# A change to a kernel

A Trainium2 kernel in raw Bass. Each change is traced through the code before it is run; then its result is given, and at the end why.

## The inputs

From the reference program:

~~~python
D_MODEL = 1024
BATCH = 1
SEQ = 512
DEPTH = 2
GRID_W = 64
CTX_LEN = 256
N_MIXERS = 2
N_FNET_LAYERS = (DEPTH + 1) // 2
N_RWKV_LAYERS = DEPTH // 2
N_VRES_LAYERS = N_RWKV_LAYERS - 1
FNET_GROUPS = 4
FNET_GROUP_DIM = D_MODEL // FNET_GROUPS
HEAD_SIZE = 64
N_HEADS = D_MODEL // HEAD_SIZE
D_DECAY_LORA = 64
D_AAA_LORA = 64
D_MV_LORA = 32
D_GATE_LORA = 128
N_DIRS = 2
N_EXPERTS = 16
D_EXPERT = 1024
CAPACITY_FACTOR = 2
NORM_EPS = 1e-6
LNX_EPS = 64e-5
CHUNK = 128
D_MIX = D_MODEL
GMLP_HEADS = 4
GMLP_HEAD_DIM = 64
GMLP_W = GMLP_HEADS * GMLP_HEAD_DIM
SSD_HEADS = 6
SSD_HEAD_DIM = 64
SSD_W = SSD_HEADS * SSD_HEAD_DIM
SSD_GROUPS = 2
SSD_STATE = 64
SSD_CONV = 4
SSD_XBC = SSD_W + 2 * SSD_GROUPS * SSD_STATE
MLA_HEADS = 6
MLA_NOPE = 64
MLA_ROPE = 32
MLA_V = 64
MLA_W = MLA_HEADS * MLA_V
MLA_Q_RANK = 384
MLA_KV_RANK = 256
ROPE_BASE = 10000.0
D_FF = 4 * D_MODEL
EPS = 1e-6
IN_WIDTHS = (2 * GMLP_W, SSD_W, SSD_XBC, SSD_HEADS, MLA_Q_RANK, MLA_KV_RANK, MLA_ROPE)
def setup_inputs(seed=0):
    out = dict(first_inputs(seed))
    for name, value in second_inputs(seed + 1).items():
        if name != "x":
            out[name + "_2"] = value
    return out
def setup_inputs(seed=0):
    import zlib
    import numpy as np
    out = dict(_drawn_inputs(seed))
    spreads = {}
    factors = {'ada_b': 3.055,
     'fnet_bo': 8.0,
     'rw_w1': 3.51,
     'rw_w2': 3.481,
     'rw_lnx_b': 8.0,
     'gmlp_v_norm_g_2': 8.0,
     'gmlp_b_s_2': 8.0,
     'ssd_conv_b_2': 2.832,
     'ssd_norm_g_2': 4.084,
     'mla_q_norm_g_2': 8.0,
     'mla_kv_norm_g_2': 8.0,
     'final_norm_g_2': 2.816}
    for name, (base, spread) in spreads.items():
        noise = np.random.default_rng([zlib.crc32(name.encode()), seed]).standard_normal(out[name].shape)
        drawn = base * np.exp(spread * noise) if base else spread * noise
        out[name] = __import__('jax').numpy.asarray(drawn.astype(out[name].dtype))
    for name, factor in factors.items():
        out[name] = (out[name] * factor).astype(out[name].dtype)
    return out
~~~

## The kernel

This version passes the check below. Parts that the changes do not touch are left out, as marked.

~~~python
import math
from contextlib import ExitStack
import numpy as np
import concourse.bass as bass
from concourse import mybir
F32 = mybir.dt.float32
F32R = mybir.dt.float32r
ALU = mybir.AluOpType
ACT = mybir.ActivationFunctionType
AX = mybir.AxisListType.X
P = 128
D = 1024
KT = D // P
TX, TC = 512, 256
TA = TX + TC
SEGS = ((0, TX), (TX, TC))
XSEG = ((0, TX),)
NE = 16
CAPX, CAPC = 2 * TX // NE, 2 * TC // NE
SLOT = 2048
NSLOT = 8
CH = 64
NCHX, NCHC = TX // CH, TC // CH
NCH = NCHX + NCHC
LEVELS = 6
STREAMS = ("kk", "kka0", "kka1", "kd0", "kd1", "lw0", "lw1", "v", "r", "g")
VEC_PARTS = {}
STOP = None
def vec_layout():
    off, at = 0, {}
# ... lines 31 to 35 left out
        at[name] = off
        off += n
    return at, off
VEC, NVEC = vec_layout()
def weight_plan(a):
    plan = []
    def cols(name, src, width=256):
# ... lines 43 to 103 left out
def build(nc, a, out, table):
    marks = {}
    ctx = ExitStack()
    with ctx:
        def sb(name, shape):
            return ctx.enter_context(nc.sbuf_tensor(name, shape, F32))
        def semaphore(name):
# ... lines 111 to 115 left out
        X, X_r = both("X", [P, KT, TA])
        H, H_r = both("H", [P, KT, TA])
        ring, ring_r = both("ring", [P, NSLOT, SLOT])
        vec = sb("vec", [P, NVEC])
        ident = sb("ident", [P, P])
        ones = sb("ones", [P, P])
        bones = sb("bones", [P, P])
        id64 = sb("id64", [P, 64])
        iota = sb("iota", [P, 64])
# ... lines 125 to 131 left out
        ps = ctx.enter_context(nc.psum_tensor("ps", [P, 8, 512], F32))
        dram = {s: nc.dram_tensor(f"st_{s}", (P, KT, TA), F32).ap() for s in STREAMS}
# ... lines 134 to 144 left out
        sems = {
            "T": semaphore("tensor_done"), "V": semaphore("vector_done"),
            "A": semaphore("scalar_done"), "G": semaphore("pool_done"),
            "const": semaphore("constants_loaded"), "out": semaphore("output_stored"),
        }
        for i in range(NSLOT):
            sems[f"slot{i}"] = semaphore(f"weight_slot_{i}_loaded")
        for i in range(5):
            sems[f"st{i}"] = semaphore(f"stage_tile_{i}_stored_by_pool")
            sems[f"sa{i}"] = semaphore(f"stage_tile_{i}_stored_by_scalar")
        for i in range(2):
            sems[f"ld{i}"] = semaphore(f"chunk_buffer_{i}_loaded")
        sems["aux"] = semaphore("stage_constants_loaded")
        tensor_done, vector_done, scalar_done, pool_done = (sems[e] for e in "TVAG")
        inputs_in, constants_in, output_out = sems["const"], sems["aux"], sems["out"]
        count = dict.fromkeys(sems, 0)
        waited = {}
        def did(e, ins, name=None, by=1):
            count[e] += by
            if name is not None:
                assert name not in marks, name
                marks[name] = (e, count[e])
        def at(step):
            e, v = table.get(step, ("T", 1)) if not table else table[step]
            return sems[e], v
        def later(eng, step):
            e, v = table.get(step, ("T", 1)) if not table else table[step]
            fresh = waited.get((eng.engine, e), 0) < v
            if fresh:
                waited[eng.engine, e] = v
            return fresh
        def own(eng, e):
            waited[eng.engine, e] = count[e]
            return sems[e], count[e]
        def phase(eng, e, name):
            marks[f"ph.{name}.{e}"] = (e, count[e])
            for other in "TVAG":
                if other != e and table and table[f"ph.{name}.{other}"][1] > 0:
# ... lines 183 to 186 left out
        def bank(pe, key):
            b = nbank[0] % 8
            nbank[0] += 1
            if owner[b] is not None:
# ... lines 191 to 195 left out
        def tile(eng, key):
            if later(eng, key):
                eng.wait_ge(*at(key))
            return ps[:, table["bank." + key][1] if table else 0, :]
        plan = weight_plan(a)
        place = {name: (i % NSLOT, src.shape if src is not None else None) for i, (name, src) in enumerate(plan)}
        def weight(pe, name, of=ring):
            if later(pe, "w." + name):
                pe.wait_ge(*at("w." + name))
            s, (rows, cols) = place[name]
# ... lines 206 to 239 stand in the diff
        NEXT = {"moe0": "n1", "post": "m1", "moe1": "fg", "wout0": "n30", "mlp0": "n21", "wout1": "n31", "mlp1": "end"}
        EARLY = list(NEXT.values()) if STOP is None else list(NEXT.values())[:-1]
        def residual_scalar(act, tag, segs, norm, tiles=range(KT)):
            w = sum(s[1] for s in segs)
            for m in tiles if norm in EARLY else ():
                if later(act, f"{tag}.x{m}"):
                    act.wait_ge(*at(f"{tag}.x{m}"))
                did(A_, act.activation(H[:, m, 0:w], X[:, m, 0:w], ACT.Square).then_inc(scalar_done, 1), f"{norm}.sq{m}")
        def norm_sum(dve, norm, k, w):
# ... lines 249 to 252 left out
            did(V, dve.tensor_tensor(H[:, 0, 0:w], H[:, 0, 0:w], H[:, k, 0:w], ALU.add).then_inc(vector_done, 1))
# ... lines 254 to 256 left out
        def norm_scalar(act, tag, segs, n, shift):
            w = sum(s[1] for s in segs)
            rs = small_rs
            for k in range(KT) if tag not in EARLY else ():
                did(A_, act.activation(H[:, k, 0:w], X[:, k, 0:w], ACT.Square).then_inc(scalar_done, 1), f"{tag}.sq{k}")
# ... lines 262 to 264 left out
            if shift:
                for k in range(KT):
                    if later(act, f"{tag}.g{k}"):
                        act.wait_ge(*at(f"{tag}.g{k}"))
                    for i, (s0, sn) in enumerate(segs):
                        did(A_, act.activation(H[:, k, s0:s0 + sn], H[:, k, s0:s0 + sn], ACT.Identity,
                                               bias=ada[:, shift[0] + k, i:i + 1]).then_inc(scalar_done, 1))
                    marks[f"{tag}.h{k}"] = (A_, count[A_])
        def norm_tensor(pe, tag, segs):
            if later(pe, f"{tag}.sum"):
                pe.wait_ge(*at(f"{tag}.sum"))
            for s0, sn in segs:
                b = bank(pe, f"{tag}.ss{s0}")
                did(T_, pe.matmul(b[:, 0:sn], ones[:, :], H[:, 0, s0:s0 + sn], start=True, stop=True).then_inc(tensor_done, 1), f"{tag}.ss{s0}")
        def norm_vector(dve, tag, segs, gain, shift):
# ... lines 280 to 283 left out
            for step in [f"free.{tag}.ss{s0}" for s0, _ in segs]:
                if later(dve, step):
                    dve.wait_ge(*at(step))
# ... lines 287 to 324 left out
        def ada_vector(dve, i):
# ... lines 326 to 335 left out
            for n in range(2):
                sc = ada[:, 24 * n + 8:24 * n + 16, :]
                g = vec[:, VEC["norm_g"] + 16 * i + 8 * n:VEC["norm_g"] + 16 * i + 8 * n + 8]
                did(V, dve.scalar_tensor_tensor(gsc[:, n, :, :], sc, 1.0,
                                                g.unsqueeze(2).to_broadcast([P, KT, 2]), ALU.add, ALU.mult).then_inc(vector_done, 1), f"gsc{i}.{n}")
            dve.wait_ge(*own(dve, V))
        def part(dve, i, n):
            t = tile(dve, f"ada{i}.{n}")
            o = VEC["ada_b"] + 48 * i + 12 * n
            did(V, dve.tensor_tensor(ada[:, 12 * n:12 * n + 12, :], t[:, 0:24].rearrange("p (m c) -> p m c", c=2),
                                     vec[:, o:o + 12].unsqueeze(2).to_broadcast([P, 12, 2]), ALU.add).then_inc(vector_done, 1), f"free.ada{i}.{n}")
# ... lines 347 to 451 left out
        def experts_tensor(pe, i, gather, spread):
# ... lines 453 to 495 left out
            for e in range(NE):
                xs = XS((e // 4) % 2)
                def first(nm):
# ... lines 499 to 824 left out
        def rw_vector(dve):
# ... lines 826 to 872 left out
            for m in range(KT):
# ... lines 874 to 883 left out
                else:
                    if later(dve, "s.lw1.4"):
                        dve.wait_ge(*at("s.lw1.4"))
                    if later(dve, "s.lw1.5"):
                        dve.wait_ge(*at("s.lw1.5"))
                    if later(dve, "s.lw1.6"):
                        dve.wait_ge(*at("s.lw1.6"))
                    if later(dve, "s.lw1.7"):
                        dve.wait_ge(*at("s.lw1.7"))
# ... lines 893 to 901 left out
                did(V, dve.scalar_tensor_tensor(ST[0], KS[m % 2], col("kk", m), RN, ALU.mult, ALU.mult).then_inc(vector_done, 1))
# ... lines 903 to 910 left out
        def rw_scalar(act):
            def store_decay(n):
# ... lines 913 to 915 left out
                did(f"sa{n % 4}", act.dma_start(*stored(f"lw{d}", m, n % 4, TA)).then_inc(sems[f"sa{n % 4}"], 16), f"s.lw{d}.{m}", by=16)
            def store_keys(m):
                if later(act, f"kout.{m}"):
                    act.wait_ge(*at(f"kout.{m}"))
                for s, stream in enumerate(("kk", "kka0", "kka1", "kd0", "kd1")):
                    did(f"sa{s}", act.dma_start(*stored(stream, m, s, TA)).then_inc(sems[f"sa{s}"], 16), f"s.{stream}.{m}", by=16)
# ... lines 922 to 940 left out
            for m in range(KT):
# ... lines 942 to 944 left out
                for s0, sn in SEGS:
                    t = tile(act, f"k.{m}.{s0}")
                    did(A_, act.activation(KS[m % 2][:, s0:s0 + sn], t[:, 0:sn], ACT.Copy).then_inc(scalar_done, 1), f"free.k.{m}.{s0}")
                marks[f"ks.{m}"] = (A_, count[A_])
                act.wait_ge(*own(act, A_))
                if m:
                    for step in [f"kn.{m - 1}.{s0}" for s0, _ in SEGS]:
                        if later(act, step):
                            act.wait_ge(*at(step))
                did(A_, act.activation(SQ, KS[m % 2], ACT.Square, scale=col("kk", m)).then_inc(scalar_done, 1), f"ksq.{m}")
# ... lines 955 to 966 left out
            if later(act, f"s.kd1.{KT - 1}"):
                act.wait_ge(*at(f"s.kd1.{KT - 1}"))
            if later(act, f"s.kd0.{KT - 1}"):
                act.wait_ge(*at(f"s.kd0.{KT - 1}"))
            if later(act, f"s.kka1.{KT - 1}"):
                act.wait_ge(*at(f"s.kka1.{KT - 1}"))
            if later(act, f"s.kka0.{KT - 1}"):
                act.wait_ge(*at(f"s.kka0.{KT - 1}"))
            if later(act, f"s.kk.{KT - 1}"):
                act.wait_ge(*at(f"s.kk.{KT - 1}"))
            n = 0
            for tag in ("v", "r", "g"):
                if tag == "g":
                    lora("lg", 0, ACT.Sigmoid, XSEG)
                for m in range(KT):
# ... lines 982 to 985 left out
                    for s0, sn in SEGS if tag == "v" else XSEG:
                        t = tile(act, f"{tag}.{m}.{s0}")
                        did(A_, act.activation(ST[s][:, s0:s0 + sn], t[:, 0:sn], ACT.Copy).then_inc(scalar_done, 1), f"free.{tag}.{m}.{s0}")
                    marks[f"{tag}o.{m}"] = (A_, count[A_])
                    n += 1
        def rw_pool(pool):
            def store(stream, m, s, w, after):
                if later(pool, after):
                    pool.wait_ge(*at(after))
                did(f"st{s}", pool.dma_start(*stored(stream, m, s, w)).then_inc(sems[f"st{s}"], 16), f"s.{stream}.{m}", by=16)
# ... lines 996 to 1003 left out
            for s in range(4):
                pool.wait_ge(sems[f"st{s}"], count[f"st{s}"])
            for step in [f"s.{x}.{KT - 1}" for x in ("kk", "kka0", "kka1", "kd0", "kd1")]:
                if later(pool, step):
                    pool.wait_ge(*at(step))
        LD = H[:, :, :].rearrange("p k t -> p (k t)").rearrange("p (b s n) -> p b s n", b=2, s=6)
# ... lines 1010 to 1017 left out
        BK = [take_scr(KT, 2, CH) for _ in range(2)]
        AR = [[take_scr(KT, 2, CH) for _ in range(2)],
              [X[:, :, TX + 128 * d:TX + 128 * d + 128].rearrange("p k (s t) -> p k s t", s=2) for d in range(2)]]
        def held(n, off, *dims):
            t = ring[:, place[f"hold.{n}"][0], off:off + int(np.prod(dims))]
            return t.rearrange("p (a b) -> p a b", b=dims[1])
        SC = [take_scr(NE, 128), held(0, 0, NE, 128)]
        NM4 = [take_scr(LEVELS * 8, CH), None]
        NM = [[NM4[0][:, 8 * l:8 * l + 8, :] for l in range(LEVELS)],
              [held(1 + l // 4, (l % 4) * 512, 8, CH) for l in range(LEVELS)]]
        XI, XT, GT, QB = ([take_scr(8, CH), held(3, 512 * n, 8, CH)] for n in range(4))
        BKT = [take_scr(NE, CH), held(2, 1024, NE, CH)]
        SV = [take_scr(NE, CH), held(4, 0, NE, CH)]
        ZS = [take_scr(8, CH) for _ in range(2)]
        MD = take_scr(2, 128)
        LM = take_scr(2, LEVELS * CH)
        RST = take_scr(512)
        PT = take_scr(4, 8)
        def units():
            for step in range(NCH):
                pair = []
                for d in range(2):
                    s = step - NCHC
                    if s < 0:
                        c = NCHX + (step if d == 0 else NCHC - 1 - step)
                    else:
                        c = s if d == 0 else NCHX - 1 - s
                    pair.append((2 * step + d, d, c, s >= 0, s < NCHX // 2))
                yield pair
        def rows(q):
            return slice(64 * q, 64 * q + 64)
        def odd(t, q):
            return t.rearrange("p (j q) c -> p j q c", q=2)[:, :, q, :]
        def pairs(t):
            return t[:, 0:256].rearrange("p (j c) -> p j c", c=CH)
        def chunk_streams(d, img):
# ... lines 1054 to 1084 stand in the diff
                    if later(act, f"til{u - 1}"):
                        act.wait_ge(*at(f"til{u - 1}"))
                if later(act, f"cs{u}"):
                    act.wait_ge(*at(f"cs{u}"))
                did(A_, act.activation(EM, EM, ACT.Exp).then_inc(scalar_done, 1))
                did(A_, act.activation(EN, CS, ACT.Exp, scale=-1.0).then_inc(scalar_done, 1))
                did(A_, act.activation(EP, CS, ACT.Exp).then_inc(scalar_done, 1), f"exps{u}")
            steps = list(units())
            did("sa0", act.dma_start(RST, a["rst"]).then_inc(sems["sa0"], 16), by=16)
            did("sa0", act.dma_start(MD[:, :, :], a["md"].rearrange("p (d c) -> p d c", d=2)).then_inc(sems["sa0"], 16), by=16)
            did("sa0", act.dma_start(LM[:, :, :], a["lm"].rearrange("p (d c) -> p d c", d=2)).then_inc(sems["sa0"], 16), "wkvc", by=16)
            for u, d, c, img, first in steps[0]:
                for n, s in chunk_streams(d, False):
                    did(f"sa{1 + d}", act.dma_start(LD[:, d, n, :].rearrange("p (k t) -> p k t", t=CH),
                                                dram[s][:, :, c * CH:c * CH + CH]).then_inc(sems[f"sa{1 + d}"], 16), by=16)
                marks[f"ld{u}"] = (f"sa{1 + d}", count[f"sa{1 + d}"])
            exps(*steps[0][0])
# ... lines 1102 to 1110 stand in the diff
                            t = tile(act, f"G{u}.{l}.{g}")
                            did(A_, act.activation(GT[d][:, 4 * g:4 * g + 4, :], pairs(t), ACT.Copy).then_inc(scalar_done, 1), f"free.G{u}.{l}.{g}")
                    if n + 1 < len(steps) and l >= 4:
                        exps(*steps[n + 1][l - 4])
                for u, d, c, img, first in pair:
                    for g in range(2):
                        t = tile(act, f"Q{u}.{g}")
                        did(A_, act.activation(QB[d][:, 4 * g:4 * g + 4, :], pairs(t), ACT.Copy).then_inc(scalar_done, 1), f"free.Q{u}.{g}")
                for u, d, c, img, first in pair:
                    for g in range(2):
                        t = pairs(tile(act, f"S{u}.{g}"))
                        for q in range(2):
                            did(A_, act.activation(odd(SV[d][rows(1 - q), 8 * g:8 * g + 8, :], q), t[rows(1 - q)], ACT.Copy).then_inc(scalar_done, 1))
                        marks[f"free.S{u}.{g}"] = (A_, count[A_])
        def wkv_vector(dve):
            did(V, dve.memset(ZS[0][:, :, :], 0.0).then_inc(vector_done, 1))
            did(V, dve.memset(ZS[1][:, :, :], 0.0).then_inc(vector_done, 1), "z0")
# ... lines 1128 to 1130 left out
            def v3(t):
                return t.rearrange("p (j t) -> p j t", t=CH)
            def flat(t):
                return t.rearrange("p j t -> p (j t)")
            def scan(u, d, c, img, first):
                if later(dve, f"ld{u}"):
                    dve.wait_ge(*at(f"ld{u}"))
                ld = LD[:, d]
                cs, lw = (CS, ld[:, 4, :]) if d == 0 else (CS[:, ::-1], ld[:, 4, ::-1])
                did(V, dve.tensor_tensor_scan(cs, RST, lw, 0.0, ALU.mult, ALU.add).then_inc(vector_done, 1))
                dve.wait_ge(*own(dve, V))
                did(V, dve.tensor_tensor(EM, CS, ld[:, 4, :], ALU.subtract).then_inc(vector_done, 1), f"cs{u}")
            def tildes(u, d, c, img, first):
                ld = LD[:, d]
# ... lines 1145 to 1150 left out
                did(V, dve.scalar_tensor_tensor(r[:, :, 0, :], v3(ld[:, 2, :]), -1.0, v3(EM), ALU.mult, ALU.mult).then_inc(vector_done, 1))
                if img:
                    did(V, dve.tensor_tensor(r[:, :, 1, :], v3(ld[:, 5, :]), v3(EP), ALU.mult).then_inc(vector_done, 1))
                for q in range(2):
                    did(V, dve.tensor_tensor(b[rows(q), :, 1 - q, :], v3(ld[rows(q), 3, :]), v3(EN[rows(q)]), ALU.mult).then_inc(vector_done, 1))
                    did(V, dve.tensor_tensor(b[rows(q), :, q, :], v3(ld[rows(q), 0, :]), v3(EN[rows(q)]), ALU.mult).then_inc(vector_done, 1))
                e = CH - 1 if d == 0 else 0
                did(V, dve.tensor_copy(PT[:, u % 4, :], v3(EP)[:, :, e]).then_inc(vector_done, 1), f"til{u}")
            steps = list(units())
            for un in steps[0]:
                scan(*un)
                tildes(*un)
            idb = id64[:, :].unsqueeze(1).to_broadcast([P, 8, CH])
            for n, pair in enumerate(steps):
# ... lines 1165 to 1175 stand in the diff
                    did(V, dve.tensor_tensor(XI[d][:, :, :], NM[d][0], idb, ALU.add).then_inc(vector_done, 1), f"xi{u}.0.0")
                    marks[f"xi{u}.0.1"] = marks[f"xi{u}.0.0"]
# ... lines 1178 to 1189 stand in the diff
                            t = pairs(tile(dve, f"P{u}.{l}.{g}"))
                            x = XI[d][:, 4 * g:4 * g + 4, :]
                            did(V, dve.tensor_tensor(x, t, x, ALU.add).then_inc(vector_done, 1), f"xi{u}.{l}.{g}")
                            marks[f"free.P{u}.{l}.{g}"] = (V, count[V])
                        if l < LEVELS - 1:
                            dve.wait_ge(*own(dve, V))
                            for g in range(2):
                                did(V, dve.transpose(flat(XT[d][:, 4 * g:4 * g + 4, :]),
                                                     flat(XI[d][:, 4 * g:4 * g + 4, :])).then_inc(vector_done, 1), f"xt{u}.{l}.{g}")
                    if n + 1 < len(steps):
                        if l >= 4:
                            tildes(*steps[n + 1][l - 4])
                        if l in (3, 4):
                            scan(*steps[n + 1][l - 3])
                if img:
                    for u, d, c, img, first in pair:
                        for g in range(2):
                            t = pairs(tile(dve, f"Y{u}.{g}"))
                            y = YA[:, 4 * g:4 * g + 4, c * CH:c * CH + CH]
                            ins = dve.tensor_copy(y, t) if first else dve.tensor_tensor(y, t, y, ALU.add)
                            did(V, ins.then_inc(vector_done, 1), f"free.Y{u}.{g}")
                for u, d, c, img, first in pair:
                    for g in range(2):
                        t = pairs(tile(dve, f"Z{u}.{g}"))
                        z = ZS[d][:, 4 * g:4 * g + 4, :]
                        did(V, dve.tensor_tensor(z, t, z, ALU.add).then_inc(vector_done, 1), f"free.Z{u}.{g}")
                dve.wait_ge(*own(dve, V))
                for u, d, c, img, first in pair:
                    z = ZS[d][:, :, :]
                    did(V, dve.tensor_tensor(z, z, PT[:, u % 4, :].unsqueeze(2).to_broadcast([P, 8, CH]), ALU.mult).then_inc(vector_done, 1), f"zn{u}")
        def wkv_tensor(pe):
            def each(g):
                return [(j, q, slice((j % 4) * CH, (j % 4) * CH + CH)) for j in range(4 * g, 4 * g + 4) for q in range(2)]
            for pair in units():
                for u, d, c, img, first in pair:
                    bk, ar = BK[d], AR[(u // 2) % 2][d]
                    if later(pe, f"til{u}"):
                        pe.wait_ge(*at(f"til{u}"))
# ... lines 1228 to 1230 left out
                    for g in range(2):
                        for q in range(2):
# ... lines 1233 to 1236 left out
                            did(T_, ins.then_inc(tensor_done, 1), f"A{u}.{2 * g + q}")
# ... lines 1238 to 1250 left out
                for l in range(1, LEVELS):
                    for u, d, c, img, first in pair:
                        if later(pe, f"nm{u}.{l}"):
                            pe.wait_ge(*at(f"nm{u}.{l}"))
                        for g in range(2):
# ... lines 1256 to 1258 left out
                            for j, q, o in each(g):
                                ins = pe.matmul(b[rows(q), o], NM[d][l][rows(q), j, :], XT[d][rows(q), j, :],
                                                start=True, stop=True)
                            did(T_, ins.then_inc(tensor_done, 1), f"G{u}.{l}.{g}")
                    for u, d, c, img, first in pair:
                        for g in range(2):
# ... lines 1265 to 1267 left out
                            if later(pe, f"xi{u}.{l - 1}.{g}"):
                                pe.wait_ge(*at(f"xi{u}.{l - 1}.{g}"))
                            for j, q, o in each(g):
                                ins = pe.matmul(b[rows(q), o], GT[d][rows(q), j, :], XI[d][rows(q), j, :],
                                                start=True, stop=True)
                            did(T_, ins.then_inc(tensor_done, 1), f"P{u}.{l}.{g}")
                for u, d, c, img, first in pair:
                    ar = AR[(u // 2) % 2][d]
                    if later(pe, f"free.V{u}.0"):
                        pe.wait_ge(*at(f"free.V{u}.0"))
                    if later(pe, f"free.V{u}.1"):
                        pe.wait_ge(*at(f"free.V{u}.1"))
                    for step in [f"zn{u - 2}"] if u >= 2 else []:
                        if later(pe, step):
                            pe.wait_ge(*at(step))
                    for g in range(2):
# ... lines 1284 to 1290 stand in the diff
                    for g in range(2):
                        b = bank(pe, f"S{u}.{g}")
                        if later(pe, f"free.Q{u}.{g}"):
                            pe.wait_ge(*at(f"free.Q{u}.{g}"))
                        if later(pe, f"xi{u}.{LEVELS - 1}.{g}"):
                            pe.wait_ge(*at(f"xi{u}.{LEVELS - 1}.{g}"))
                        for j, q, o in each(g):
                            ins = pe.matmul(b[rows(q), o], XI[d][rows(q), j, :], QB[d][rows(q), j, :], start=True, stop=True)
                        did(T_, ins.then_inc(tensor_done, 1), f"S{u}.{g}")
                if img:
                    for u, d, c, img, first in pair:
                        ar = AR[(u // 2) % 2][d]
                        for g in range(2):
                            b = bank(pe, f"Y{u}.{g}")
                            if later(pe, f"free.S{u}.{g}"):
# ... lines 1306 to 1313 stand in the diff
                        b = bank(pe, f"Z{u}.{g}")
                        if later(pe, f"free.S{u}.{g}"):
                            pe.wait_ge(*at(f"free.S{u}.{g}"))
                        if later(pe, f"free.T{u}.1"):
                            pe.wait_ge(*at(f"free.T{u}.1"))
                        for j, q, o in each(g):
                            ins = pe.matmul(b[rows(q), o], BKT[d][:, 2 * j + q, :], SV[d][:, 2 * j + q, :],
                                            start=True, stop=True)
                        did(T_, ins.then_inc(tensor_done, 1), f"Z{u}.{g}")
            for n in range(5):
                marks[f"wf.hold.{n}"] = (T_, count[T_])
        PL = [S(4096 + 2560 * b, 5, 512) for b in range(4)]
        PW = [[S(14336 + 2560 * b + 512 * n, 512) for n in range(5)] for b in range(2)]
        def post_pool(pool):
            for m in range(KT):
# ... lines 1329 to 1335 left out
                did(G_, pool.tensor_tensor(YC, YC, BV, ALU.add).then_inc(pool_done, 1))
                pool.wait_ge(*own(pool, G_))
                did(G_, pool.tensor_tensor(YA[:, m, :], YC, PL[m % 4][:, 4, :], ALU.mult).then_inc(pool_done, 1), f"yo.{m}")
# ... lines 1339 to 1374 left out
        def post_scalar(act):
            def loads(m):
                for n, s in enumerate(("r", "kd0", "kd1", "v", "g")):
                    did(f"sa{m % 4}", act.dma_start(PL[m % 4][:, n, :], dram[s][:, m, 0:TX]).then_inc(sems[f"sa{m % 4}"], 16), by=16)
                marks[f"pl.{m}"] = (f"sa{m % 4}", count[f"sa{m % 4}"])
# ... lines 1380 to 1410 left out
        def post_tensor(pe):
            def one(key, src, after=None):
# ... lines 1413 to 1416 left out
                did(T_, pe.matmul(b, bones[:, :], src, start=True, stop=True).then_inc(tensor_done, 1), key)
# ... lines 1418 to 1424 left out
            linear_tensor(pe, "wo", "wo", lambda k, s0, sn: YA[:, k, s0:s0 + sn], XSEG, lambda k: f"yo.{k}")
# ... lines 1426 to 1442 left out
        def mla_pool(pool, l):
            did("aux", pool.dma_start(TR[HR, :, :], a["rope"].rearrange("p (s t) -> p s t", s=2)).then_inc(constants_in, 16), by=16)
            did("aux", pool.dma_start(NEG, a["neg"]).then_inc(constants_in, 16), f"mlac{l}", by=16)
# ... lines 1446 to 1887 left out
        def ssd_vector(dve, l):
# ... lines 1889 to 1960 left out
            for c in range(4):
# ... lines 1962 to 1965 left out
                for g in range(2):
                    dd = DEC[rows(g), 1, 6 * c + 3 * g:6 * c + 3 * g + 3].unsqueeze(2).to_broadcast([64, 3, 64])
                    did(V, dve.tensor_tensor(STT_[rows(g), :].rearrange("p (h c) -> p h c", c=64),
                                             HS[rows(g), c, :].rearrange("p (h c) -> p h c", c=64), dd, ALU.mult).then_inc(vector_done, 1))
# ... lines 1970 to 1973 left out
            for m in range(3):
# ... lines 1975 to 1977 left out
                for q in range(2):
                    if later(dve, f"{t0}ea{2 * m + q}"):
                        dve.wait_ge(*at(f"{t0}ea{2 * m + q}"))
                    did(V, dve.tensor_tensor(MIX[rows(q), 2 + m, :], to[rows(q), :], ABS[rows(q), 2 * m + q, :], ALU.mult).then_inc(vector_done, 1))
# ... lines 1982 to 2062 left out
        def mlp_scalar(act, l):
            t0 = f"i{l}."
            slots = mlp_slots(l)
            def high_weights(j):
# ... lines 2067 to 2069 left out
                if j >= 2:
                    if later(act, "wf." + slots[j - 2][4]):
                        act.wait_ge(*at("wf." + slots[j - 2][4]))
                did(A_, act.activation(WHI[j % 2], ring[:, place[name][0], :], ACT.Copy).then_inc(scalar_done, 1), f"wh.{name}")
            high_weights(0)
            for k in range(KT):
                did(A_, act.activation(HHI[:, k, :], H[:, k, 0:TX], ACT.Copy).then_inc(scalar_done, 1), f"{t0}hh{k}")
            high_weights(1)
            for j, (half, kind, i, n, name) in enumerate(slots):
                if kind == 1:
# ... lines 2080 to 2085 left out
                    for f in (16 * half + 2 * i, 16 * half + 2 * i + 1):
                        if later(act, f"{t0}rl{f}"):
                            act.wait_ge(*at(f"{t0}rl{f}"))
                        if half and f == 16:
                            if later(act, f"wf.{slots[15][4]}"):
                                act.wait_ge(*at(f"wf.{slots[15][4]}"))
                        did(A_, act.activation(HBH[:, f % 16, :], RL[:, f % 2, :], ACT.Copy).then_inc(scalar_done, 1), f"{t0}hbh{f}")
# ... lines 2093 to 2096 left out
        def mlp_vector(dve, l):
            t0 = f"i{l}."
            slots = mlp_slots(l)
            def low_weights(j):
# ... lines 2101 to 2104 left out
                did(V, dve.tensor_tensor(ring_r[:, at_slot, :], ring[:, at_slot, :], WHI[j % 2].bitcast(F32), ALU.subtract).then_inc(vector_done, 1), f"ws.{name}")
            low_weights(0)
            for k in range(KT):
                if later(dve, f"{t0}hh{k}"):
                    dve.wait_ge(*at(f"{t0}hh{k}"))
                did(V, dve.tensor_tensor(H_r[:, k, 0:TX], H[:, k, 0:TX], HHI[:, k, :].bitcast(F32), ALU.subtract).then_inc(vector_done, 1), f"{t0}hl{k}")
            low_weights(1)
            for j, (half, kind, i, n, name) in enumerate(slots):
# ... lines 2113 to 2126 left out
                    low_weights(j + 2)
        def stages():
            names = ["ada0", "n0", "fnet", "m0", "moe0", "ada1", "n1", "rw", "wkv", "post", "m1", "moe1", "fg"]
            for l in range(2):
                names += [f"n2{l}", f"mla{l}", f"gmlp{l}", f"ssd{l}", f"wout{l}", f"n3{l}", f"mlp{l}"]
            names = names[:names.index(STOP) + 1] if STOP else names
            return names + ["end"]
        def vgain(name, i):
# ... lines 2135 to 2140 stand in the diff
                pe.wait_ge(*at("const"))
            for st in stages():
                if st in ("ada0", "ada1"):
                    ada_tensor(pe, int(st[3]))
                elif st in ("n0", "m0", "n1"):
                    norm_tensor(pe, st, SEGS)
                elif st == "m1" or st == "fg" or st[:2] in ("n2", "n3") or st == "end":
                    norm_tensor(pe, st, XSEG)
                elif st == "fnet":
                    fnet_tensor(pe)
                elif st[:3] == "moe":
                    moe_tensor(pe, int(st[3]))
                elif st == "rw":
                    rw_tensor(pe)
                elif st == "wkv":
                    wkv_tensor(pe)
                elif st == "post":
                    post_tensor(pe)
                elif st[:3] == "mla":
                    mla_tensor(pe, int(st[3]))
                elif st[:4] == "gmlp":
                    gmlp_tensor(pe, int(st[4]))
                elif st[:3] == "ssd":
                    ssd_tensor(pe, int(st[3]))
                elif st[:4] == "wout":
                    l = int(st[4])
                    linear_tensor(pe, f"wo{l}", f"i{l}.wout", lambda k, s0, sn: MIX[:, k, s0:s0 + sn], XSEG,
                                  lambda k: f"i{l}.mix")
                elif st[:3] == "mlp":
                    mlp_tensor(pe, int(st[3]))
                if st not in ("ada0", "ada1", "end"):
                    phase(pe, T_, st)
        @block.vector
        def _(dve):
# ... lines 2175 to 2179 left out
            if later(dve, "const"):
                dve.wait_ge(*at("const"))
            did(V, dve.tensor_scalar(small[:, 32:40], vec[:, VEC["ka"]:VEC["ka"] + 8], -1.0, 1.0, ALU.mult, ALU.add).then_inc(vector_done, 1))
            for st in stages():
# ... lines 2184 to 2189 left out
                elif st == "fg":
                    norm_vector(dve, st, XSEG, vgain("final_g", 0), False)
                    dve.wait_ge(*own(dve, V))
                    for k in range(KT):
                        did(V, dve.tensor_copy(X[:, k, 0:TX], H[:, k, 0:TX]).then_inc(vector_done, 1))
# ... lines 2195 to 2198 left out
                elif st == "end":
                    if STOP is None:
                        norm_vector(dve, st, XSEG, vgain("fin2", 0), False)
                    else:
# ... lines 2203 to 2207 left out
                        did(V, dve.tensor_copy(H[:, :, 0:TX], X[:, :, 0:TX]).then_inc(vector_done, 1))
# ... lines 2209 to 2233 left out
        def _(act):
            if later(act, "const"):
                act.wait_ge(*at("const"))
            if later(act, "eps"):
                act.wait_ge(*at("eps"))
            did(A_, act.activation(csil[:, :, 0:2], vec[:, VEC["c"]:VEC["c"] + 16].rearrange("p (k c) -> p k c", c=2),
                                   ACT.Silu).then_inc(scalar_done, 1), "csil")
            for st in stages():
                if st in ("n0", "m0", "n1"):
                    norm_scalar(act, st, SEGS, KT, (0,) if st[0] == "n" else (24,))
                elif st == "m1":
                    norm_scalar(act, st, XSEG, KT, (24,))
                elif st == "fg" or st[:2] in ("n2", "n3") or st == "end":
                    norm_scalar(act, st, XSEG, KT, None)
                elif st == "fnet":
                    fnet_scalar(act)
                elif st[:3] == "moe":
                    moe_scalar(act, int(st[3]))
                elif st == "rw":
                    rw_scalar(act)
                elif st == "wkv":
                    wkv_scalar(act)
                elif st == "post":
                    post_scalar(act)
                elif st[:3] == "mla":
                    mla_scalar(act, int(st[3]))
                elif st[:4] == "gmlp":
                    gmlp_scalar(act, int(st[4]))
                elif st[:3] == "ssd":
                    ssd_scalar(act, int(st[3]))
                elif st[:4] == "wout":
                    residual_scalar(act, f"wo{st[4]}", XSEG, NEXT[st])
                elif st[:3] == "mlp":
                    mlp_scalar(act, int(st[3]))
                if st not in ("ada0", "ada1", "end"):
                    phase(act, A_, st)
                    act.wait_ge(*own(act, A_))
        @block.gpsimd
        def _(pool):
            for st in stages():
                if st[:3] == "moe":
                    moe_pool(pool, int(st[3]))
                elif st == "rw":
                    rw_pool(pool)
                elif st == "wkv":
                    wkv_pool(pool)
                elif st == "post":
                    post_pool(pool)
                elif st[:3] == "mla":
                    mla_pool(pool, int(st[3]))
                elif st[:4] == "gmlp":
                    gmlp_pool(pool, int(st[4]))
                elif st[:3] == "ssd":
                    ssd_pool(pool, int(st[3]))
                if st not in ("ada0", "ada1", "end"):
                    phase(pool, G_, st)
                    if count[G_]:
                        pool.wait_ge(*own(pool, G_))
# ... lines 2292 to 2296 left out
def constants():
# ... lines 2298 to 2311 left out
    c["iota"] = np.tile(np.arange(64), (P, 1))
    e = np.arange(NE)[:, None, None]
    pair = 2 * np.arange(8)[None, :, None] + (i // 64)[None, None]
# ... lines 2315 to 2339 left out
def layout(x):
# ... lines 2341 to 2354 left out
    vecs = np.zeros((P, NVEC), np.float32)
# ... lines 2356 to 2375 left out
def kernel(**inputs):
# ... lines 2377 to 2379 left out
    table = {}
    for _ in range(2):
        nc = bacc.Bacc("TRN2", target_bir_lowering=False, num_devices=1)
        aps = {k: nc.dram_tensor(f"in_{k}", v.shape, mybir.dt.from_np(v.dtype), kind="ExternalInput").ap()
               for k, v in arrays.items()}
        out = nc.dram_tensor("outT", (D, TX), F32, kind="ExternalOutput").ap()
        table = build(nc, aps, out, table)
    r = run_bass_kernel_spmd(nc, [{f"in_{k}": v for k, v in arrays.items()}], core_ids=[0])
    return np.ascontiguousarray(r.results[0]["outT"].T)[None]
~~~

## The check

Each version is built for the chip and then run in the instruction-level simulator with its race detector on. The run must end, and the outputs must be finite and agree with the reference within bounds. A version can fail by a data race, a semaphore race, a deadlock, NaN or inf, wrong values, a read of memory that it has not written, or a refusal by the build. The simulator fills memory that was never written with NaN and refuses most reads of bytes that still belong to an earlier tile.

## Change 1, to the kernel above

~~~diff
--- before.py
+++ after.py
@@ -206,34 +206,24 @@
             n = max(1, rows // P)
             return of[0:min(P, rows), s, 0:n * cols].rearrange("p (k c) -> p k c", c=cols)
         block = ctx.enter_context(nc.Block())
-        @block.sync
-        def _(sp):
-            def load(dst, src, name):
-                did("const", sp.dma_start(dst, src).then_inc(inputs_in, 16), by=16)
-            load(vec[:, :], a["vecs"], "c")
-            load(ident[:, :], a["ident"], "c")
-            load(bones[:, :], a["bones"], "c")
-            load(id64[:, :], a["id64"], "c")
-            load(iota[:, :], a["iota"], "c")
-            load(X[:, :, 0:TX], a["xT"].rearrange("(k p) t -> p k t", p=P), "c")
-            load(X[:, :, TX:TA], a["ctxT"].rearrange("(k p) t -> p k t", p=P), "c")
-            marks["const"] = ("const", count["const"])
-            for i, (name, src) in enumerate(plan):
-                if STOP is not None and not table.get("wf." + name) and table:
-                    break
-                if src is None:
-                    continue
-                if i >= NSLOT:
-                    if later(sp, "wf." + plan[i - NSLOT][0]):
-                        sp.wait_ge(*at("wf." + plan[i - NSLOT][0]))
-                rows, cols = src.shape
-                n = max(1, rows // P)
-                dst = ring[0:min(P, rows), i % NSLOT, 0:n * cols].rearrange("p (k c) -> p k c", c=cols)
-                did(f"slot{i % NSLOT}", sp.dma_start(dst, src.rearrange("(k p) c -> p k c", p=min(P, rows))).then_inc(sems[f"slot{i % NSLOT}"], 16), "w." + name, by=16)
-            if later(sp, "final"):
-                sp.wait_ge(*at("final"))
-            did("out", sp.dma_start(out.rearrange("(k p) t -> p k t", p=P), H[:, :, 0:TX]).then_inc(output_out, 16), by=16)
-            sp.wait_ge(sems["out"], 16)
+        def wkv_loads(sp):
+            for step in [f"s.{x}.{KT - 1}" for x in ("kk", "kka0", "kka1", "kd0", "kd1")]:
+                if later(sp, step):
+                    sp.wait_ge(*at(step))
+            for m in range(4, KT):
+                for step in (f"s.lw1.{m}", f"s.v.{m}", f"s.r.{m}", f"s.g.{m}"):
+                    if later(sp, step):
+                        sp.wait_ge(*at(step))
+            for pair in list(units())[1:]:
+                for u, d, c, img, first in pair:
+                    if later(sp, f"til{u - 2}"):
+                        sp.wait_ge(*at(f"til{u - 2}"))
+                    if later(sp, f"V{u - 2}.1"):
+                        sp.wait_ge(*at(f"V{u - 2}.1"))
+                    for n, s in chunk_streams(d, img):
+                        did(f"ld{d}", sp.dma_start(LD[:, d, n, :].rearrange("p (k t) -> p k t", t=CH),
+                                                   dram[s][:, :, c * CH:c * CH + CH]).then_inc(sems[f"ld{d}"], 16), by=16)
+                    marks[f"ld{u}"] = (f"ld{d}", count[f"ld{d}"])
         V, A_, T_, G_ = "V", "A", "T", "G"
         def col(name, i):
             return vec[:, VEC[name] + i:VEC[name] + i + 1]
@@ -1054,31 +1044,21 @@
             names = [f"kd{d}", "v", "kk", f"kka{d}", f"lw{d}"] + (["r"] if img else [])
             return sorted(enumerate(names), key=lambda x: x[0] != 4)
         def wkv_pool(pool):
-            def loads(u, d, c, img, first):
-                if u >= 2:
-                    if later(pool, f"til{u - 2}"):
-                        pool.wait_ge(*at(f"til{u - 2}"))
-                    if later(pool, f"V{u - 2}.1"):
-                        pool.wait_ge(*at(f"V{u - 2}.1"))
-                for n, s in chunk_streams(d, img):
-                    did(f"ld{d}", pool.dma_start(LD[:, d, n, :].rearrange("p (k t) -> p k t", t=CH),
-                                                          dram[s][:, :, c * CH:c * CH + CH]).then_inc(sems[f"ld{d}"], 16), by=16)
-                marks[f"ld{u}"] = (f"ld{d}", count[f"ld{d}"])
             steps = list(units())
             if later(pool, "wkvc"):
                 pool.wait_ge(*at("wkvc"))
             for n, pair in enumerate(steps):
                 for l in range(LEVELS):
                     for u, d, c, img, first in pair:
-                        if later(pool, f"sc{u}.3"):
-                            pool.wait_ge(*at(f"sc{u}.3"))
-                        for q in range(2):
-                            did(G_, pool.tensor_tensor(
-                                NM[d][l][rows(1 - q)], odd(SC[d][rows(1 - q)], q)[:, :, 0:CH],
-                                LM[rows(1 - q), d, l * CH:l * CH + CH].unsqueeze(1).to_broadcast([64, 8, CH]), ALU.mult).then_inc(pool_done, 1))
-                        marks[f"nm{u}.{l}"] = (G_, count[G_])
-                    if n + 1 < len(steps) and l in (2, 3):
-                        loads(*steps[n + 1][l - 2])
+                        if later(pool, f"nb{u}.3"):
+                            pool.wait_ge(*at(f"nb{u}.3"))
+                        if n and later(pool, f"P{u - 2}.{LEVELS - 1}.1"):
+                            pool.wait_ge(*at(f"P{u - 2}.{LEVELS - 1}.1"))
+                        if l == 0 and n and later(pool, f"xi{u - 2}.0.0"):
+                            pool.wait_ge(*at(f"xi{u - 2}.0.0"))
+                        did(G_, pool.tensor_tensor(
+                            NM[d][l], odd(SC[d], 1)[:, :, 0:CH],
+                            LM[:, d, l * CH:l * CH + CH].unsqueeze(1).to_broadcast([P, 8, CH]), ALU.mult).then_inc(pool_done, 1), f"nm{u}.{l}")
         def wkv_scalar(act):
             def exps(u, d, c, img, first):
                 if u:
@@ -1102,9 +1082,23 @@
             exps(*steps[0][1])
             for n, pair in enumerate(steps):
                 for u, d, c, img, first in pair:
+                    for b4 in range(4):
+                        t = tile(act, f"A{u}.{b4}").rearrange("p (h c) -> p h c", c=128)
+                        g, q = divmod(b4, 2)
+                        if n and later(act, f"nm{u - 2}.{LEVELS - 1}"):
+                            act.wait_ge(*at(f"nm{u - 2}.{LEVELS - 1}"))
+                        did(A_, act.activation(odd(SC[d][rows(1 - q), 8 * g:8 * g + 8, :], 1)[:, :, 0:CH],
+                                               t[rows(1 - q), :, 0:CH], ACT.Copy).then_inc(scalar_done, 1), f"nb{u}.{b4}")
+                for u, d, c, img, first in pair:
                     for q in range(2):
                         t = tile(act, f"T{u}.{q}")
                         did(A_, act.activation(odd(BKT[d], q), t.rearrange("p (h c) -> p h c", c=CH), ACT.Copy).then_inc(scalar_done, 1), f"free.T{u}.{q}")
+                for u, d, c, img, first in pair:
+                    for g in range(2):
+                        t = tile(act, f"V{u}.{g}")[0:64, :].rearrange("p (j q c) -> p j q c", q=2, c=CH)
+                        for q in range(2):
+                            did(A_, act.activation(odd(SV[d][rows(q), 8 * g:8 * g + 8, :], q), t[:, :, q, :], ACT.Copy).then_inc(scalar_done, 1))
+                        marks[f"free.V{u}.{g}"] = (A_, count[A_])
                 for l in range(1, LEVELS):
                     for u, d, c, img, first in pair:
                         for g in range(2):
@@ -1165,11 +1159,15 @@
                 for u, d, c, img, first in pair:
                     for b4 in range(4):
                         t = tile(dve, f"A{u}.{b4}").rearrange("p (h c) -> p h c", c=128)
-                        w = 128 if img else CH
                         g, q = divmod(b4, 2)
-                        did(V, dve.tensor_tensor(odd(SC[d][:, 8 * g:8 * g + 8, :], q)[:, :, 0:w], t[:, :, 0:w],
-                                                 MD[:, d, 0:w].unsqueeze(1).to_broadcast([P, 4, w]), ALU.mult).then_inc(vector_done, 1), f"sc{u}.{b4}")
-                        marks[f"free.A{u}.{b4}"] = (V, count[V])
+                        if later(dve, f"nb{u}.{b4}"):
+                            dve.wait_ge(*at(f"nb{u}.{b4}"))
+                        did(V, dve.tensor_tensor(odd(SC[d][rows(q), 8 * g:8 * g + 8, :], 0)[:, :, 0:CH], t[rows(q), :, 0:CH],
+                                                 MD[rows(q), d, 0:CH].unsqueeze(1).to_broadcast([64, 4, CH]), ALU.mult).then_inc(vector_done, 1))
+                        if img:
+                            did(V, dve.tensor_tensor(odd(SC[d][:, 8 * g:8 * g + 8, :], q)[:, :, CH:2 * CH], t[:, :, CH:2 * CH],
+                                                     MD[:, d, CH:2 * CH].unsqueeze(1).to_broadcast([P, 4, CH]), ALU.mult).then_inc(vector_done, 1))
+                        marks[f"free.A{u}.{b4}"] = marks[f"sc{u}.{b4}"] = (V, count[V])
                 for u, d, c, img, first in pair:
                     if later(dve, f"nm{u}.0"):
                         dve.wait_ge(*at(f"nm{u}.0"))
@@ -1178,12 +1176,6 @@
                     dve.wait_ge(*own(dve, V))
                     did(V, dve.transpose(flat(XT[d][:, :, :]), flat(XI[d][:, :, :])).then_inc(vector_done, 1), f"xt{u}.0.0")
                     marks[f"xt{u}.0.1"] = marks[f"xt{u}.0.0"]
-                for u, d, c, img, first in pair:
-                    for g in range(2):
-                        t = tile(dve, f"V{u}.{g}")[0:64, :].rearrange("p (j q c) -> p j q c", q=2, c=CH)
-                        for q in range(2):
-                            did(V, dve.tensor_copy(odd(SV[d][rows(q), 8 * g:8 * g + 8, :], q), t[:, :, q, :]).then_inc(vector_done, 1))
-                        marks[f"free.V{u}.{g}"] = (V, count[V])
                 for l in range(1, LEVELS):
                     for u, d, c, img, first in pair:
                         for g in range(2):
@@ -1284,7 +1276,7 @@
                         b = bank(pe, f"Q{u}.{g}")
                         for j, q, o in each(g):
                             pe.matmul(b[rows(1 - q), o], ar[rows(q), j, 0, :], ZS[d][rows(q), j, :], start=True, stop=False)
-                            ins = pe.matmul(b[rows(1 - q), o], SC[d][rows(q), 2 * j + q, 0:CH],
+                            ins = pe.matmul(b[rows(1 - q), o], SC[d][rows(q), 2 * j, 0:CH],
                                             SV[d][rows(q), 2 * j + q, :], start=False, stop=True)
                         did(T_, ins.then_inc(tensor_done, 1), f"Q{u}.{g}")
                 for u, d, c, img, first in pair:
@@ -1306,8 +1298,9 @@
                                 pe.wait_ge(*at(f"free.S{u}.{g}"))
                             for j, q, o in each(g):
                                 pe.matmul(b[rows(q), o], ZS[d][rows(q), j, :], ar[rows(q), j, 1, :], start=True, stop=False)
-                                ins = pe.matmul(b[rows(q), o], SV[d][:, 2 * j + q, :], SC[d][:, 2 * j + q, CH:2 * CH],
-                                                start=False, stop=True)
+                                for p in range(2):
+                                    ins = pe.matmul(b[rows(q), o], SV[d][rows(p), 2 * j + q, :], SC[d][rows(p), 2 * j + q, CH:2 * CH],
+                                                    start=False, stop=p == 1)
                             did(T_, ins.then_inc(tensor_done, 1), f"Y{u}.{g}")
                 for u, d, c, img, first in pair:
                     for g in range(2):
@@ -2135,6 +2128,36 @@
             return lambda s, k: col(name, 8 * i + k)
         def again(n):
             return lambda s, k: gsc[:, n, k, s:s + 1]
+        @block.sync
+        def _(sp):
+            def load(dst, src, name):
+                did("const", sp.dma_start(dst, src).then_inc(inputs_in, 16), by=16)
+            load(vec[:, :], a["vecs"], "c")
+            load(ident[:, :], a["ident"], "c")
+            load(bones[:, :], a["bones"], "c")
+            load(id64[:, :], a["id64"], "c")
+            load(iota[:, :], a["iota"], "c")
+            load(X[:, :, 0:TX], a["xT"].rearrange("(k p) t -> p k t", p=P), "c")
+            load(X[:, :, TX:TA], a["ctxT"].rearrange("(k p) t -> p k t", p=P), "c")
+            marks["const"] = ("const", count["const"])
+            for i, (name, src) in enumerate(plan):
+                if STOP is not None and not table.get("wf." + name) and table:
+                    break
+                if src is None:
+                    continue
+                if name == "wo.0":
+                    wkv_loads(sp)
+                if i >= NSLOT:
+                    if later(sp, "wf." + plan[i - NSLOT][0]):
+                        sp.wait_ge(*at("wf." + plan[i - NSLOT][0]))
+                rows, cols = src.shape
+                n = max(1, rows // P)
+                dst = ring[0:min(P, rows), i % NSLOT, 0:n * cols].rearrange("p (k c) -> p k c", c=cols)
+                did(f"slot{i % NSLOT}", sp.dma_start(dst, src.rearrange("(k p) c -> p k c", p=min(P, rows))).then_inc(sems[f"slot{i % NSLOT}"], 16), "w." + name, by=16)
+            if later(sp, "final"):
+                sp.wait_ge(*at("final"))
+            did("out", sp.dma_start(out.rearrange("(k p) t -> p k t", p=P), H[:, :, 0:TX]).then_inc(output_out, 16), by=16)
+            sp.wait_ge(sems["out"], 16)
         @block.tensor
         def _(pe):
             if later(pe, "const"):
~~~

### Trace

1. Hunks in order.
- H1: the `@block.sync` body leaves; `wkv_loads(sp)` is new: chunk loads into `LD` (a view of `H`) on `ld0`/`ld1`, issued by SP, with waits on `s.*` stores, `til{u-2}`, `V{u-2}.1`.
- H2: the Pool `loads` go; `NM[d][l]` becomes one 128-partition op reading `odd(SC[d], 1)[:, :, 0:CH]`; waits `nb{u}.3`, `P{u-2}.5.1`, `xi{u-2}.0.0`; the wait on `sc{u}.3` goes.
- H3: ScalarE copies half of PSUM tile `A{u}.{b4}` into odd slots of `SC` (`nb`), and takes over the `V` copies into `SV`.
- H4: VectorE writes even slots of `SC`, columns 0:64, rows(q), and columns 64:128 when `img`, after `nb{u}.{b4}`.
- H5: the VectorE `V` copies go.
- H6: the Q matmul reads `SC` slot `2 * j`.
- H7: the last Y matmul splits into p = 0, 1, each with 64 contraction rows.
- H8: the sync block returns, calling `wkv_loads` before `wo.0`.

2. H1, H8: do the loads wait for every store? `chunk_streams` reads kd, v, kk, kka, lw, r. The five key streams use `sa0`..`sa4`, one each; the wait at m = 7 is for the cumulative count, so it covers m = 0..6, and the earlier `s.lw*` stores on `sa{n % 4}` too, provided they are issued before the keys. VectorE's waits on `s.lw1.4`..`s.lw1.7` inside the key loop point that way. v, r, g go on `st{s}`; waits at m = 4..7 cover four semaphores if the stage index rotates by 4. That rotation is in left-out lines 982 to 985 and 996 to 1003. In addition, u = 2 waits `til0`, which follows `ld0`, ScalarE's first load after the `rw` phase. No gap shows in the printed lines.

3. Write after read on `LD[:, d]`. u = 2 (d = 0) waits `til0` and `V0.1`; u = 13 waits `til11`, `V11.1`; u = 23 waits `til21`, `V21.1`. These are the waits Pool had. `scan` waits the full count `ld{u}`: 5 × 16 per context unit, 6 × 16 per image unit. A second batch on `ld{d}` starts only after `til{u-2}`, which follows that wait, so the counts do not mix.

4. Can SP block the pipeline? SP now holds at `wo.0` until `til21` and `V21.1`. The wkv stage calls no `weight` in the printed lines, and `hold.*` entries have `src is None`. `wo.0` is needed in `post` only. `til2` needs `ld2`, which needs `til0` and `V0.1`; both come earlier in step 0. No cycle forms here.

5. H3, H4: is bank `A` shared by two engines at once? For b4 = 0 ScalarE reads rows 64:128, columns 0:64 of each head; VectorE waits `nb{u}.0` before any read of that bank. `free.A` is marked on VectorE, after both readers, so TensorE reuses the bank safely. `V` tiles now have ScalarE as sole reader, with `free.V` on ScalarE.

6. New `SC` layout. b4 = 0 (g = 0, q = 0): ScalarE fills rows 64:128, slots 1, 3, 5, 7; VectorE fills rows 0:64, slots 0, 2, 4, 6. b4 = 1 (q = 1): ScalarE rows 0:64 of the odd slots, VectorE rows 64:128 of the even slots. b4 = 2, 3 do the same for slots 8..15. Odd slot 2j+1, rows(1-q), holds head 2j+q, which is what the old Pool op read per q; all 128 rows are written by `nb{u}.3`. Even slot 2j, rows(q), holds head 2j+q masked, matching H6. Every byte read is written first. The odd slots lose the `MD` factor; whether `LM` alone masks enough depends on left-out lines of `constants()`.

7. Write after read on `SC` and `NM`. ScalarE's rewrite waits `nm{u-2}.5`, Pool's last read. VectorE's rewrite of even slots follows `tile(dve, A{u})`, a TensorE completion later than `Q{u-2}` and `Y{u-2}`; the Trainium skill, TensorE: Matmul & The Clock Gate, states that matmuls end in program order. Pool's rewrite of `NM` waits `P{u-2}.5.1` (after all `G{u-2}` reads) and, for level 0, `xi{u-2}.0.0`. The removed wait on `sc{u}.3` is not needed, since Pool now reads only ScalarE's bytes.

8. Does Q still wait for VectorE's `SC`? Before, `free.V` on VectorE covered it. Now `P{u}.l.g` waits `xi{u}.{l-1}.{g}`, a VectorE count later than the `sc` writes, and P precedes Q on TensorE. `SV` rows(q) are rewritten after `tile(act, V{u})`, later than `Z{u-2}`. Both orders hold.

9. Bank rotation with ScalarE's new order. Per step TensorE produces A, T, V tiles in left-out lines 1228 to 1250, possibly per unit. If the order is A0 (4), T0 (2), V0 (2), then A1 takes the banks of A0, freed by VectorE after `nb0.*`, which ScalarE does first. T1 needs `free.T0`, done after `nb1.*`, which needs only A1. V1 needs `free.V0`, done after T1. That order resolves without a cycle.

10. H7: where do the split matmuls write? First image step: step 4, u = 8, g = 0, j = 0, q = 0, `o` = 0:64. The sequence into `b[0:64, 0:64]` is: `ZS` rows 0:64 (start), then p = 0 with operands on partitions 0:64, then p = 1 with operands on partitions 64:128. p = 0 and p = 1 are different row tiles, back to back, with no wait between, into the same bank, partitions and columns. For q = 1 into `b[64:128, 0:64]`: rows 64:128, then 0:64, then 64:128, two switches. The arithmetic is unchanged, since the two halves sum to the old 128-row product.

11. Is that legal? The Trainium skill, PSUM — Partial Sum Buffer, states that different row tiles must not write one bank at the same time, that software has to synchronise them, and that such writes into one bank and quadrant were measured to raise the collision error. Program-order completion does not exclude overlap, as matmuls of distinct row groups run concurrently. In the passing code, G, P, S and Q pair row tile q with one output half, so each quadrant sees one row tile, and the old Y closing matmul used the full 128 rows. H7 is the first place where two 64-row tiles write the same quadrants. No line separates them.

12. Weighing. Steps 2 to 9 close on printed waits, leaving the `MD` question of step 6 as a possible wrong value that would show only at the end. The unsynchronised row tiles of steps 10 and 11 occur on every schedule, from `Y8.0` on. The forecast is a PSUM bank conflict, reported as a data race.

Verdict before the run: it fails with a data race (chance of passing: 22 in 100).

### Result

The version failed with a data race.

~~~text
PsumBankConflict: PSUM bank conflict (core 0): PE WRITE(ps) and the earlier PE WRITE(ps) both use PSUM bank 3, partitions 0-31, and nothing orders them: the earlier instruction is PE instruction #6636 and engine PE is only synchronized with PE instructions through #6610. PSUM collision: two Tensor Engine matmuls from different row tiles (stationary operands at SBUF partitions 0 and 64, tiling mode 64x64) write the same PSUM bank quadrant (partitions 0-63 and 0-63) without ordering. The PE array runs different row tiles of one tiling mode concurrently; on trn2 this is NRT error 1004 (PSUM_COLLISION) at 4 or more fp32 columns per matmul and silently wrong sums at 1-2 columns.
Prior Instruction I-8868 :  PE Matmult out=[dt.float32@ps_set+1536:[[4096, 64], [1, 64]]] in=[dt.float32@scr_set+10304:[[22900, 64], [1, 64]], dt.float32@scr_set+18432:[[22900, 64], [1, 64]]] start_tensor_calc=False stop_tensor_calc=False tile_size=(64, 64) tile_position=(0, 0) 
Current Instruction I-8869 :  PE Matmult out=[dt.float32@ps_set+1536:[[4096, 64], [1, 64]]] in=[dt.float32@scr_set+1475904:[[22900, 64], [1, 64]], dt.float32@scr_set+1484032:[[22900, 64], [1, 64]]] start_tensor_calc=False stop_tensor_calc=True tile_size=(64, 64) tile_position=(64, 0) 
~~~

## Trying a fix

Steps 10 and 11: I-8868 (`tile_position=(0, 0)`) and I-8869 (`tile_position=(64, 0)`) are p = 0 and p = 1 of H7's closing Y product in bank 3. One 128-row matmul fits: `SC` columns `CH:2 * CH` and `SV` still have every row written.

~~~diff
--- before.py
+++ after.py
@@ -1299,7 +1299,6 @@
                             for j, q, o in each(g):
                                 pe.matmul(b[rows(q), o], ZS[d][rows(q), j, :], ar[rows(q), j, 1, :], start=True, stop=False)
-                                for p in range(2):
-                                    ins = pe.matmul(b[rows(q), o], SV[d][rows(p), 2 * j + q, :], SC[d][rows(p), 2 * j + q, CH:2 * CH],
-                                                    start=False, stop=p == 1)
+                                ins = pe.matmul(b[rows(q), o], SV[d][:, 2 * j + q, :], SC[d][:, 2 * j + q, CH:2 * CH],
+                                                start=False, stop=True)
                             did(T_, ins.then_inc(tensor_done, 1), f"Y{u}.{g}")
                 for u, d, c, img, first in pair:
~~~

Each Y accumulation again has the form that passed before: the `ZS` matmul on `rows(q)`, then one over all 128 rows. No two different 64-row tiles then meet in one quadrant. Counts, banks and space stay as they are. The remaining risk is what the early stop hid: masking of the odd `SC` slots by `LM` alone, whose contents stand in left-out lines, and the later chunk loads on SP. Their printed waits hold, so a pass is more likely than not. Chance of passing: 80 in 100.

The patched version passed the check.

The pass confirms, in the simulator only, that restoring the 128-row closing product removes the conflict and that no second fault was behind it; the patched version was not run on a chip. The patch cures the fault and adds no wait. It gives up H7 and keeps H1 to H6 and H8, none of which a run tested alone. The printed lines show no other such split to mend.

## Why change 1 failed

The rule comes from the message and from the Trainium skill, PSUM — Partial Sum Buffer: two different row tiles of one tiling mode must not write one bank quadrant unsynchronised, even within one accumulation. It was measured as an error from 4 fp32 columns up; with 64 columns a chip would be harmed too (not run). Before the change, one product over all 128 rows per column group protected these lines.

The trace in hindsight. Steps 10 and 11 decided it, with the right cause and the right pair, p = 0 against p = 1. One phrase in step 2 is false: "`ld0`, ScalarE's first load after the `rw` phase". The loads of `RST`, `MD` and `LM` come before it; the ordering argument is unaffected. In step 1, "half of PSUM tile" overstates H3: ScalarE copies a quarter of each `A` tile, 64 of its 128 rows and 64 of the 128 columns of each head. Nothing later depends on it.

Steps 2, 4, 6 and 9 rested on left-out lines, as did the claim "first place" in step 11. The patched version differs from the failing one only in the Y block. Its pass therefore settles, in the simulator, the `MD` doubt of step 6, the store waits of step 2 and the bank rotation of step 9.

To carry over. When a change splits a 128-row matmul into row tiles, list for each PSUM bank and quadrant the operand start partitions of the matmuls that no wait separates. Two different row tiles of one tiling mode writing the same quadrant of one bank with no wait between them can collide, even within one accumulation group.
